# A change to a kernel

A Trainium2 kernel in raw Bass. Each change is traced through the code before it is run; then its result is given, and at the end why.

## The inputs

From the reference program:

~~~python
D_MODEL = 1024
BATCH = 1
SEQ = 256
DEPTH = 2
DEC_BATCH = 8
DEC_SEQ = 8
PAST_LEN = 2048
PAGE_SIZE = 128
N_META = 16
SSD_EXPAND = 2
D_INNER = SSD_EXPAND * D_MODEL
HEAD_DIM = 64
N_HEADS = D_INNER // HEAD_DIM
N_GROUPS = 4
D_STATE = 128
CONV_K = 4
CONV_DIM = D_INNER + 2 * N_GROUPS * D_STATE
CHUNK = 128
POOL_WINDOWS = (2, 4, 8, 16)
N_POOL_GROUPS = 4
POOL_DIM = D_MODEL
POOL_GROUP_DIM = POOL_DIM // N_POOL_GROUPS
MAX_WIN = 16
D_FF = ((8 * D_MODEL // 3 + 127) // 128) * 128
IN_COLS = D_INNER + CONV_DIM + N_HEADS + POOL_DIM + 2 * D_MODEL
EPS = 1e-6
kernel_name = 'hybrid_ssd_pool_macaron_decode_step'
~~~

The reference program's inputs, by name, type and shape:

~~~text
x_prompt: float32 [1, 256, 1024]
x_sample: float32 [8, 8, 1024]
state_ssm: float32 [2, 8, 32, 64, 128]
state_conv: float32 [2, 8, 3, 3072]
state_pool: float32 [2, 8, 15, 1024]
meta_tokens: float32 [16, 1024]
ln_ffn1_pre: float32 [2, 1024]
ln_ffn1_post: float32 [2, 1024]
ffn1_w_in: float32 [2, 1024, 5632]
ffn1_w_out: float32 [2, 2816, 1024]
ln_mix_pre: float32 [2, 1024]
ln_mix_post: float32 [2, 1024]
w_in: float32 [2, 1024, 8224]
conv_w: float32 [2, 4, 3072]
conv_b: float32 [2, 3072]
dt_bias: float32 [2, 32]
a_log: float32 [2, 32]
d_skip: float32 [2, 32]
ssd_norm: float32 [2, 2048]
w_ssd_branch: float32 [2, 2048, 1024]
pool_w: float32 [2, 4, 256, 256]
pool_scale: float32 [2, 1024]
w_pool_branch: float32 [2, 1024, 1024]
w_out: float32 [2, 1024, 1024]
ln_ffn2_pre: float32 [2, 1024]
ln_ffn2_post: float32 [2, 1024]
ffn2_w_in: float32 [2, 1024, 5632]
ffn2_w_out: float32 [2, 2816, 1024]
~~~

## The kernel

This version passes the check below. Parts that the changes do not touch are left out, as marked.

~~~python
from contextlib import ExitStack
import concourse.bass as bass
from concourse import mybir
from concourse.alu_op_type import AluOpType as ALU
ACT = mybir.ActivationFunctionType
F32 = mybir.dt.float32
F32R = mybir.dt.float32r
P = 128
D_MODEL, D_FF, D_INNER, DEPTH = 1024, 2816, 2048, 2
N_HEADS, HEAD_DIM, N_GROUPS, D_STATE = 32, 64, 4, 128
SEQS, STEPS, N_META, SEQ = 8, 8, 16, 256
CONV_K, MAX_WIN = 4, 16
EPS = 1e-6
KD, KF, KI = D_MODEL // P, D_FF // P, D_INNER // P
# ... lines 15 to 20 stand in the diff
CW = SEQS * CSTRIDE + HIST + N_META + SEQ
CP = SEQS * CSTRIDE
PHIST = MAX_WIN - 1
PSTRIDE = STEPS + PHIST
PW = SEQS * PSTRIDE + PHIST + N_META + SEQ
PP = SEQS * PSTRIDE
CKEEP = HIST * (SEQS + 1)
PKEEP = PHIST * (SEQS + 1)
UT = 8
RING = 4
OUT_UNITS = 3
AHEAD = 2
G_F1A, G_F1B, G_MA, G_MB, G_F2A, G_F2B = (KD * i for i in range(6))
G_SSD = 6 * KD
G_D = G_SSD + KI
G_PS = G_D + KI
# ... lines 37 to 40 left out
NPAR = G_AL + N_HEADS
# ... lines 42 to 46 left out
C_ONE = C_LAT0 + P
C_META = C_ONE + P
# ... lines 49 to 51 left out
NCON = C_CNT + 4 * PHIST
N_G = 2 * (2 * KF + KD) + 1 + 2 * N_GROUPS + 2 * KI + 3 * KD + KD + 2 * KD + KD
N_A = 3 * KD
N_B = 2 * KF + KI + 3 * KD
N_HI = N_A + N_B
N_VAL = 2 * KF + KI + 5 * KD
N_GATE = 2 * KF + KI + 2 * KD
# ... lines 59 to 61 left out
N_STAT = 7
N_PBT = 2
ST_F1A, ST_F1B, ST_MA, ST_Y, ST_MB, ST_F2A, ST_F2B = range(N_STAT)
V_F1, V_X1, V_Y = KD, KD + KF, 2 * KD + KF
V_U = V_Y + KI
V_MG, V_X2, V_F2 = V_U + KD, V_U + 2 * KD, V_U + 3 * KD
H_F1, H_X1, H_Y = KD, KD + KF, 2 * KD + KF
H_U = H_Y + KI
H_PW, H_MG, H_X2, H_F2 = (H_U + KD * i for i in range(1, 5))
# ... lines 71 to 74 left out
PHASES = {
    "f1i": (2 * KF, 2 * KF), "f1o": (OUT_UNITS * KD, KD), "dt": (1, 1), "bc": (2 * N_GROUPS, 2 * N_GROUPS),
    "ssd": (2 * KI, 2 * KI), "mix": (4 * KD, 3 * KD), "pw": (len(PW_UNITS), KD),
    "pbr": (2 * KD, 2 * KD), "wo": (KD, KD), "f2i": (2 * KF, 2 * KF), "f2o": (OUT_UNITS * KD, KD),
}
U0, M0 = {}, {}
UNITS = N_M = 0
for _name, (_u, _m) in PHASES.items():
    U0[_name], M0[_name] = UNITS, N_M
    UNITS, N_M = UNITS + _u, N_M + _m
assert N_M == N_G and UNITS % RING == 0 and SEQS == UT
def z_at(t, last):
    return 2 * t + (1 if last else 2)
def slot_of(phase, n):
    return (U0[phase] + n) % RING
def z_bank(last):
    return SB_BANK if last else Z_BANK
TILES_PER_GROUP = KI // N_GROUPS
XS_BANK, Z_BANK = 1, 0
CB_BANK = [(g + 2) % N_GROUPS for g in range(N_GROUPS)]
# ... lines 95 to 100 stand in the diff
    shape[at] = n
    return v.broadcast_to(shape)
def seqs(ap, stride):
    return ap.rearrange("p (b s) -> p b s", s=stride)
def build(nc, x_in, wts, par_in, con_in, own_dram, cst_in, pst_in, ssm_in, y_out, ssm_out, conv_out, pool_out):
    with ExitStack() as ctx:
        def sb(name, shape, dt=F32):
            return ctx.enter_context(nc.sbuf_tensor(name, shape, dt))
        def sem(name):
            return ctx.enter_context(nc.semaphore(name))
        align = 32
        b_at = -(-nc.sbuf_base // align) * align
        bhi = sb("bhi", [P, KF, T], F32R)
        blo = sb("blo", [P, KF, T], F32R)
        tail_at = [b_at + KI * T * 4, b_at + (KF + KI) * T * 4]
        tail = [nc.alloc_sbuf_tensor_at(f"tail{i}", [P, (KF - KI) * T], F32, offset=o) for i, o in enumerate(tail_at)]
        x = sb("x", [P, KD, T])
        ahi = sb("ahi", [P, KD, T], F32R)
        alo = sb("alo", [P, KD, T], F32R)
        wraw = sb("wraw", [P, RING, UT * P])
        whi = sb("whi", [P, RING, UT * P], F32R)
        wlo = sb("wlo", [P, RING, UT * P], F32R)
        fo = sb("fo", [P, KD, T])
        bc = sb("bc", [P, 2 * N_GROUPS, T])
        par = sb("par", [P, DEPTH, NPAR])
        con = sb("con", [P, NCON])
# ... lines 127 to 131 left out
        acc = sb("acc", [P, T])
        rpre = sb("rpre", [P, T])
        rpost = sb("rpost", [P, T])
        t_a = sb("t_a", [P, RING, T])
        t_b = sb("t_b", [P, RING, T])
        sq = sb("sq", [P, RING, T])
# ... lines 138 to 190 left out
        gb = [ctx.enter_context(nc.psum_tensor(f"gb{i}", [P, 512], F32)) for i in range(RING)]
        kb = [ctx.enter_context(nc.psum_tensor(f"kb{i}", [P, 512], F32)) for i in range(4)]
# ... lines 193 to 203 left out
        g_out = sem("gemm_bank_evicted")
        a_done = sem("a_tile_ready")
        b_done = sem("b_tile_ready")
        hi_done = sem("hi_part_ready")
        gate_done = sem("gate_ready")
        val_in = sem("value_ready")
        sum_done = sem("square_of_output_summed")
        sq_done = sem("square_ready")
# ... lines 212 to 220 left out
        x_sum = sem("square_of_x_summed")
# ... lines 222 to 249 left out
        st_landed = sem("states_landed")
        s_ph = sem("pool_history_landed")
        xp_in = sem("conv_input_in_place")
        hist_in = sem("conv_history_in_place")
        cso_done = sem("conv_rows_staged")
        cso_free = [sem(f"conv_rows_stored{i}") for i in range(2)]
        pso_done = sem("pool_rows_staged")
        pso_free = sem("pool_rows_stored")
# ... lines 258 to 263 stand in the diff
        @block.sync
        def _(sp_):
            def unit(u, slot):
                sp_.wait_ge(w_rawfree, u + 1)
                sp_.dma_start(wraw[:, slot, :], wts[u, :, :]).then_inc(w_landed[slot], 16)
            def units(L, u0, u1):
                with sp_.Fori(u0 // RING, u1 // RING) as i:
                    for s in range(RING):
                        unit(L * UNITS + RING * i + s, s)
            for L in range(DEPTH):
# ... lines 274 to 277 left out
            for s in range(AHEAD):
                sp_.wait_ge(w_rawfree, DEPTH * UNITS + s + 1)
                sp_.dma_start(wraw[:, s, :], wts[s, :, :]).then_inc(w_landed[s], 16)
        @block.gpsimd
        def _(pool):
            pool.sem_inc(w_rawfree, RING)
            def lo(u, s):
                pool.wait_ge(w_hi, u + 1)
                pool.tensor_tensor(wlo[:, s, :], wraw[:, s, :], whi[:, s, :].bitcast(F32), ALU.subtract).then_inc(w_lo, 1)
                pool.wait_ge(w_lo, u + 1)
                pool.sem_inc(w_rawfree, 1)
            def ahead(L, u):
                lo(L * UNITS + u + AHEAD, (u + AHEAD) % RING)
            def run(L, u0, u1):
                n = (u1 - u0) // RING
                with pool.Fori(0, n) as i:
                    for s in range(RING):
                        lo(L * UNITS + u0 + AHEAD + RING * i + s, (u0 + AHEAD + s) % RING)
# ... lines 296 to 310 stand in the diff
                    lo(L * UNITS + u + 1 + AHEAD, slot_of("ssd", 2 * q + 1 + AHEAD))
                pool.wait_ge(dec_done, L + 1)
                pool.wait_ge(st_landed, 16 * (L * KI + t) + 16)
                pool.wait_ge(so_free, 16 * (L * KI + t) + 16)
                ds_ = dec[:, 2 * DK:].rearrange("p (b h) -> p b h", b=SEQS)[:, :, bass.ds(2 * t, 2)]
                pool.tensor_tensor(so[:, 0:SEQS * P].rearrange("p (b h d) -> p b h d", b=SEQS, h=2),
                                   st[:, :].rearrange("p (b h d) -> p b h d", b=SEQS, h=2), rep(ds_, HEAD_DIM, 3), ALU.mult).then_inc(st_dec, 1)
                lo(L * UNITS + U0["ssd"] + z_at(t, last) + AHEAD, slot_of("ssd", z_at(q + 2, last) + AHEAD))
            for s in range(AHEAD):
                lo(s, s)
# ... lines 321 to 324 left out
            for L in range(DEPTH):
# ... lines 326 to 334 left out
                run(L, U0["mix"], U0["f2i"])
                sum_x(L, U0["f2i"], 2, S_X2)
                run(L, U0["f2i"] + 2, UNITS)
        @block.scalar
        def _(act):
            act.sem_inc(xbc_done, 1)
            def load_x(half):
                k = slice(KD // 2 * half, KD // 2 * (half + 1))
                act.dma_start(x[:, k, :], x_in[:, k, :]).then_inc(s_x[half], 16)
            load_x(0)
            act.dma_start(par[:, :, :], par_in).then_inc(s_x[0], 16)
            def split(u, slot):
                act.wait_ge(w_free, u + 1)
                act.activation(whi[:, slot, :], wraw[:, slot, :], ACT.Copy).then_inc(w_hi, 1)
            def ahead(L, phase, n, step=0):
                slot = slot_of(phase, n + AHEAD)
                u = L * UNITS + step + (U0[phase] + n + AHEAD)
                at = L * (UNITS // RING * 16) + step * (16 // RING) + (U0[phase] + n + AHEAD - slot) * (16 // RING) + 16
                act.wait_ge(w_landed[slot], at)
                split(u, slot)
            def root(L, n):
                act.wait_ge(stat_full, L * N_STAT + n + 1)
                e = 1 if n in (ST_F1B, ST_F2B) else 0
# ... lines 358 to 398 stand in the diff
                cv = gb[bank][:, 0:CW - HIST]
                act.wait_ge(xp_in, L * NXBC + c + 1)
                act.wait_ge(cso_free[side], L * (NXBC // 2 * 16) + pair * 16 + 16)
                act.activation(seqs(cso[:, side, 0:SEQS * HIST], HIST), seqs(xp[:, 0:CP], CSTRIDE)[:, :, STEPS:CSTRIDE], ACT.Copy)
                act.activation(cso[:, side, SEQS * HIST:CKEEP], xp[:, CW - HIST:CW], ACT.Copy).then_inc(cso_done, 1)
                act.wait_ge(cso_done, L * NXBC + c + 1)
                act.dma_start(conv_out[L * NXBC + c, :, :], cso[:, side, :]).then_inc(cso_free[side], 16)
# ... lines 406 to 408 left out
                bias = par[:, L, bass.ds(G_CB + c, 1)]
                act.activation(seqs(dst[:, 0:SAMPLE], STEPS), seqs(cv[:, 0:CP], CSTRIDE)[:, :, 0:STEPS], ACT.Silu, bias=bias)
                act.activation(dst[:, SAMPLE:T], cv[:, CP:CW - HIST], ACT.Silu, bias=bias).then_inc(xbc_done, 1)
            def head_rows(L, t):
                for h in range(2):
                    ins = act.activation(rx[:, h, :], ss[:, :].bitcast(F32), ACT.Copy, scale=con[:, bass.ds(C_SEL + 2 * t + h, 1)])
                ins.then_inc(rx_done, 1)
            def exp_l(L, t, q):
                act.wait_ge(l_full, L * KI + t + 1)
                act.activation(gb[2][:, :], gb[2][:, :], ACT.Exp)
                n0 = CHUNKS[0][1]
                act.activation(eab[:, q, :], gb[3][:, 2 * n0:2 * n0 + T], ACT.Exp).then_inc(e_exp, 1)
                act.activation(gb[3][0:n0, 0:2 * n0], gb[3][0:n0, 0:2 * n0], ACT.Exp).then_inc(l_exp, 1)
            def ssd_step(L, t, q, pair, rows, last):
                if not last:
                    ahead(L, "ssd", 1 + 2 * q, 2 * t - 2 * q)
                    exp_l(L, t + 1, 1 - q)
                    silu_xbc(L, 2 * N_GROUPS + t + 1, xs[:, 1 - q, :], pair, 1 - q, XS_BANK, rows)
                z = z_at(t, last)
                ahead(L, "ssd", z_at(q, last), 2 * t - 2 * q)
                act.wait_ge(g_out, L * N_G + M0["ssd"] + z + 1 + RING)
                zb = gb[z_bank(last)][:, 0:T]
                act.activation(zb, zb, ACT.Silu).then_inc(gate_done, 1)
                act.wait_ge(val_in, L * N_VAL + V_Y + t + 1)
                act.activation(bhi[:, t, :], zb, ACT.Copy, scale=par[:, L, bass.ds(G_SSD + t, 1)]).then_inc(hi_done, 1)
                act.activation(sq[:, 0, :], zb, ACT.Square).then_inc(sq_done, 1)
                if not last:
# ... lines 436 to 443 left out
            def evict_bt(L, g):
                act.wait_ge(bt_full, L * N_GROUPS + g + 1)
                act.activation(bt[:, g, :, :].rearrange("p c n -> p (c n)"), kb[g % 2][:, 0:3 * P], ACT.Copy).then_inc(bt_free, 1)
            def evict_cb(L, g):
                act.wait_ge(cb_full, L * N_GROUPS + g + 1)
                act.activation(cb[:, g, :], kb[CB_BANK[g]][:, 0:T], ACT.Copy).then_inc(cb_free, 1)
# ... lines 450 to 454 left out
            act.dma_start(con[:, :], con_in).then_inc(s_con, 16)
            act.dma_start(own_in, own_dram).then_inc(s_con, 16)
            act.wait_ge(s_eps, 1)
            for L in range(DEPTH):
# ... lines 459 to 469 left out
                for c in range(2 * N_GROUPS):
                    if c < 2 * N_GROUPS - 1:
                        ahead(L, "dt", c + 3)
                    if c == 1:
                        act.activation(ea[:, :], par[:, L, G_AL:G_AL + N_HEADS], ACT.Exp)
                        act.wait_ge(dt_a, L * 2 + 1)
                        act.activation(sp[:, 2, :], sp[:, 1, :], ACT.Exp, scale=-1.0).then_inc(dt_b, 1)
# ... lines 477 to 479 left out
                    if c == 2 * N_GROUPS - 1:
# ... lines 481 to 483 left out
                        act.activation(dec[:, :], kb[3][:, 0:2 * DK + SEQS * N_HEADS], ACT.Exp).then_inc(dec_done, 1)
# ... lines 485 to 502 left out
                def gate(m, first):
                    ahead(L, "mix", 0, 4 * m)
                    ahead(L, "mix", 1, 4 * m)
                    if first:
                        root(L, ST_Y)
                    ahead(L, "mix", 2, 4 * m)
                    act.wait_ge(g_out, L * N_G + M0["mix"] + 3 * m + 2 + RING)
                    act.activation(t_b[:, 0, :], t_a[:, 0, :], ACT.Sigmoid).then_inc(gate_done, 1)
                    ahead(L, "mix", 3, 4 * m)
# ... lines 512 to 516 left out
                act.wait_ge(g_full, L * N_G + M0["pw"])
                for k in range(KD):
                    act.wait_ge(val_in, L * N_VAL + V_U + k + 1)
                    act.activation(bhi[:, k, :], pooled[:, k, :], ACT.Copy).then_inc(hi_done, 1)
                g = 0
                for n, groups in enumerate(PW_UNITS):
                    ahead(L, "pw", n)
                    for m in range(2 * g, 2 * (g + groups)):
                        act.wait_ge(g_full, L * N_G + M0["pw"] + m + 1)
                        act.activation(bhi[:, KD + m, :], gb[m % RING][:, 0:T], ACT.Copy,
                                       scale=par[:, L, G_PS + m:G_PS + m + 1]).then_inc(hi_done, 1)
                    g += groups
                with act.Fori(0, KD // 2) as i:
                    for j in range(2):
                        ahead(L, "pbr", 2 * j, RING * i)
                        act.wait_ge(g_out, L * N_G + M0["pbr"] + RING * i + 2 * j + 1 + RING)
                        act.activation(t_b[:, 2 * j, :], t_a[:, 2 * j, :], ACT.Sigmoid).then_inc(gate_done, 1)
                        ahead(L, "pbr", 2 * j + 1, RING * i)
                        act.wait_ge(val_in, L * N_VAL + V_MG + 2 * i + j + 1)
                        act.activation(bhi[:, 2 * i + j, :], t_b[:, 2 * j + 1, :], ACT.Copy).then_inc(hi_done, 1)
                out_squares(L, "wo", 1)
                root(L, ST_MB)
                split_x(L, G_F2A, 2, V_X2, "f2i")
                ahead(L, "f2i", 2)
                root(L, ST_F2A)
# ... lines 542 to 552 stand in the diff
            act.wait_ge(so_free, 16 * (DEPTH * KI + 1))
        @block.vector
        def _(dve):
            dve.sem_inc(g_out, RING)
            dve.sem_inc(s_hfree, 1)
            for side in range(2):
                dve.sem_inc(cso_free[side], 16)
            dve.sem_inc(so_free, 16)
# ... lines 561 to 568 left out
            for half in range(2):
                dve.wait_ge(s_x[half], 16 * (2 - half))
                dve.sem_inc(val_in, KD // 2)
            def pcol(L, c):
                return par[:, L, bass.ds(c, 1)]
            def inverse_root(L, n):
                dve.wait_ge(sd_done, L * N_STAT + n + 1)
                dve.reciprocal(rtok[:, 1, :], rtok[:, 0, :]).then_inc(inv_done, 1)
            def inverse(L, n, dst=None, root=True):
                if root:
# ... lines 579 to 602 stand in the diff
                        split_tile(L + ahead, s, *nxt)
                    if s + 1 < KD:
# ... lines 605 to 629 stand in the diff
                dve.wait_ge(cso_done, L * NXBC + c)
                h3 = seqs(xp[:, 0:CP], CSTRIDE)
                raw = gb[bank][:, 0:T]
                dve.tensor_tensor(h3[:, :, HIST:CSTRIDE], seqs(raw[:, 0:SAMPLE], STEPS), seqs(rpre[:, 0:SAMPLE], STEPS), ALU.mult)
                dve.tensor_tensor(xp[:, CP + HIST:CW], raw[:, SAMPLE:T], rpre[:, SAMPLE:T], ALU.mult).then_inc(g_out, 1)
                dve.drain()
                dve.sem_inc(xp_in, 1)
                dve.wait_ge(hist_in, L * NXBC + c + 1)
                n = CW - HIST
                cv = gb[bank][:, 0:n]
                dve.tensor_scalar(cv, xp[:, 0:n], pcol(L, G_CW + CONV_K * c), None, ALU.mult)
                for k in range(1, CONV_K):
                    dve.drain()
                    ins = dve.scalar_tensor_tensor(cv, xp[:, k:k + n], pcol(L, G_CW + CONV_K * c + k), cv, ALU.mult, ALU.add)
                ins.then_inc(cv_in, 1)
            def group_b(g):
                n0 = CHUNKS[0][1]
                dve.tensor_copy(bcur[SAMPLE:n0, 0, :], bt[SAMPLE:n0, g, 0, :])
                dve.tensor_copy(bcur[:, 1:3, :], bt[:, g, 1:3, :]).then_inc(b_ready, 1)
            def group_b_apart(g):
                dve.tensor_tensor(bm[:, :, :], rep(bt[0:SAMPLE, g, 0, :], SEQS, 1), rep(con[0:SAMPLE, C_BLK:C_BLK + SEQS], P, 2),
                                  ALU.mult).then_inc(bm_ready, 1)
            def heads(ap, at=2):
                return rep(ap, HEAD_DIM, 3)
            def times_l(L, t, g):
                dve.wait_ge(l_exp, L * KI + t + 1)
                n0 = CHUNKS[0][1]
                l4, e4 = (v[:, :].rearrange("p (c h i) -> p c h i", c=2, h=2) for v in (lx, gb[2]))
                dve.tensor_tensor(l4, e4, rep(cb[:, g, n0:T].rearrange("p (c i) -> p c i", c=2), 2, 2), ALU.mult)
                dve.tensor_tensor(lx0[0:n0, :, :], gb[3][0:n0, 0:2 * n0].rearrange("p (h i) -> p h i", h=2),
                                  rep(cb[0:n0, g, 0:n0], 2, 1), ALU.mult).then_inc(m_done, 1)
            def times_dt(L, t):
                dve.wait_ge(xt_full, L * KI + t + 1)
                xt = kb[0][:, 0:3 * P].rearrange("p (c h d) -> p c h d", c=3, h=2)
                v = [b[:, :, :].rearrange("p c (h d) -> p c h d", h=2) for b in (xdt, xdec)]
                dve.tensor_tensor(v[0], xt, heads(dt[:, :, bass.ds(2 * t, 2)]), ALU.mult)
                dve.tensor_tensor(v[1], xt, heads(dtd[:, :, bass.ds(2 * t, 2)]), ALU.mult).then_inc(xd_done, 1)
            def ssd_step(L, t, j, g, g_next, last):
                kt, q = L * KI + t, j % 2
                if not last:
                    conv(L, 2 * N_GROUPS + t + 1, M0["ssd"] + 2 * t + 1, XS_BANK)
# ... lines 671 to 683 left out
                dve.scalar_tensor_tensor(t_a[:, 0, :], xs[:, q, :], pcol(L, G_D + t), kb[0][:, 0:T], ALU.mult, ALU.add).then_inc(y_read, 1)
                dve.drain()
                if j == TILES_PER_GROUP - 1 and not last:
# ... lines 687 to 689 left out
                if not last:
                    times_l(L, t + 1, g_next)
                z = M0["ssd"] + z_at(t, last)
                dve.wait_ge(g_full, L * N_G + z + 1)
                zb, yi = gb[z_bank(last)][:, 0:T], kb[1][:, 0:T]
                dve.tensor_tensor(zb, zb, rpre[:, :], ALU.mult).then_inc(g_out, 1)
                dve.wait_ge(e_exp, kt + 1)
                dve.wait_ge(y_full, kt + 1)
                dve.tensor_tensor(yi, yi, eab[:, q, :], ALU.mult)
                dve.drain()
                dve.tensor_tensor(t_a[:, 1, :], yi, t_a[:, 0, :], ALU.add)
                dve.drain()
                dve.wait_ge(gate_done, L * N_GATE + KF + t + 1)
                dve.tensor_tensor(zb, zb, t_a[:, 1, :], ALU.mult).then_inc(val_in, 1)
                if not last:
# ... lines 705 to 707 left out
                for b in range(2):
                    cols = slice(b * 4 * P, (b + 1) * 4 * P)
                    ins = dve.tensor_tensor(so[:, cols], so[:, cols], kb[2 + b][:, :], ALU.add)
                ins.then_inc(so_done, 1)
                dve.wait_ge(hi_done, L * N_HI + H_Y + t + 1)
                dve.wait_ge(sq_done, L * N_SQ + S_Y + t + 1)
                dve.tensor_tensor(acc[:, :], acc[:, :], sq[:, 0, :], ALU.add)
                dve.scalar_tensor_tensor(blo[:, t, :], zb, pcol(L, G_SSD + t), bhi[:, t, :].bitcast(F32),
                                         ALU.mult, ALU.subtract).then_inc(b_done, 1)
                dve.drain()
            for L in range(DEPTH):
                if L == 0:
                    for k in range(KD):
                        split_tile(L, k, G_F1A, 0)
                inverse(L, ST_F1A, rpre)
# ... lines 723 to 729 stand in the diff
                dve.drain()
                dve.sem_inc(dt_raw, 1)
                def dt_1():
                    dve.wait_ge(dt_full, L + 1)
                    for c in range(3):
                        cols = slice(c * N_HEADS, (c + 1) * N_HEADS)
                        dve.tensor_tensor(sp[:, 0, cols], kb[1][:, c * P:c * P + N_HEADS], par[:, L, G_DTB:G_DTB + N_HEADS], ALU.add)
                    dve.drain()
                    dve.scalar_tensor_tensor(sp[:, 1, :], sp[:, 0, :], -1.0, sp[:, 0, :], ALU.mult, ALU.max).then_inc(dt_a, 1)
                def dt_2():
                    dve.wait_ge(dt_b, L * N_PBT + 1)
                    dve.tensor_scalar(sp[:, 3, :], sp[:, 2, :], 1.0, None, ALU.add).then_inc(dt_a, 1)
                    dve.drain()
                    dve.tensor_scalar(sp[:, 5, :], sp[:, 3, :], -1.0, 1e-30, ALU.add, ALU.add)
# ... lines 744 to 746 left out
                def dt_3():
                    dve.wait_ge(dt_b, L * N_PBT + 2)
                    dve.tensor_scalar(sp[:, 5, :], sp[:, 4, :], 1e-30, None, ALU.add)
                    dve.drain()
                    dve.tensor_tensor(sp[:, 1, :], sp[:, 1, :], sp[:, 5, :], ALU.mult)
                    dve.drain()
                    dve.tensor_tensor(sp[:, 1, :], sp[:, 1, :], sp[:, 2, :], ALU.mult)
                    dve.drain()
                    dtf = dt[:, :, :].rearrange("p c h -> p (c h)")
                    dve.scalar_tensor_tensor(dtf, sp[:, 0, :], 0.0, sp[:, 1, :], ALU.max, ALU.add)
                    dve.drain()
                    for c in range(3):
                        ins = dve.scalar_tensor_tensor(a4[:, c, :, :], rep(dt[:, c, :], 4, 1), -1.0, rep(ea[:, :], 4, 1), ALU.mult, ALU.mult)
                    ins.then_inc(a4_done, 1)
                def rows():
                    dve.wait_ge(cum_full, L + 1)
                    cum = kb[2]
                    dve.tensor_copy(ss[0:64, :], cum[0:64, 0:T])
                    dve.tensor_copy(lst[96:128, :], cum[96:128, 0:T])
                    dve.tensor_scalar(lst[64:96, :], cum[64:96, 0:T], -1.0, None, ALU.mult)
# ... lines 767 to 770 left out
                for c in range(2 * N_GROUPS):
                    conv(L, c, M0["bc"] + c, (1 + c) % RING)
# ... lines 773 to 800 left out
                for k in range(KD):
# ... lines 802 to 808 left out
                    dve.tensor_tensor(b[:, PP + PHIST:PW], gb[U_BANK][:, SAMPLE:T], rpre[:, SAMPLE:T], ALU.mult).then_inc(g_out, 1)
# ... lines 810 to 815 left out
                    dve.tensor_tensor(t_a[:, 0, :], gb[GATE_BANK][:, 0:T], rpre[:, :], ALU.mult).then_inc(g_out, 1)
# ... lines 817 to 819 left out
                    for lvl in range(w + 1):
                        step = 1 << lvl
                        dst = win[lvl % 2]
                        dve.tensor_tensor(dst[:, done + step:PW], src[:, done + step:PW], src[:, done:PW - step], ALU.add)
                        dve.drain()
                        src, done = dst, done + step
                    p0 = PP + PHIST
                    dve.tensor_tensor(src[:, p0:p0 + PHIST], src[:, p0:p0 + PHIST], cnt[:, w, :], ALU.mult)
# ... lines 828 to 830 left out
                    dve.scalar_tensor_tensor(seqs(o[:, 0:SAMPLE], STEPS), seqs(src[:, 0:PP], PSTRIDE)[:, :, PHIST:PSTRIDE], inv,
                                             h3[:, :, PHIST:PSTRIDE], ALU.mult, ALU.subtract)
                    dve.scalar_tensor_tensor(o[:, SAMPLE:T], src[:, p0:PW], inv, b[:, p0:PW], ALU.mult, ALU.subtract).then_inc(val_in, 1)
# ... lines 834 to 836 left out
                    dve.tensor_tensor(t_a[:, 1, :], gb[SB_BANK][:, 0:T], rpost[:, :], ALU.mult).then_inc(g_out, 1)
                    dve.drain()
                    dve.wait_ge(gate_done, L * N_GATE + KF + KI + k + 1)
                    dve.tensor_tensor(fo[:, k, :], t_a[:, 1, :], t_b[:, 0, :], ALU.mult)
                    dve.drain()
                for k in range(KD):
                    dve.wait_ge(hi_done, L * N_HI + H_U + k + 1)
                    dve.tensor_tensor(blo[:, k, :], pooled[:, k, :], bhi[:, k, :].bitcast(F32), ALU.subtract).then_inc(b_done, 1)
                dve.sem_inc(s_hfree, 1)
                for m in range(KD):
                    dve.wait_ge(hi_done, L * N_HI + H_PW + m + 1)
                    dve.scalar_tensor_tensor(blo[:, KD + m, :], gb[m % RING][:, 0:T], par[:, L, G_PS + m:G_PS + m + 1],
                                             bhi[:, KD + m, :].bitcast(F32), ALU.mult, ALU.subtract).then_inc(b_done, 1)
                    dve.drain()
                    dve.sem_inc(g_out, 1)
                with dve.Fori(0, KD // 2) as i:
                    for j in range(2):
                        m, r = M0["pbr"] + RING * i + 2 * j, 2 * j
                        dve.wait_ge(g_full, L * N_G + m + 1)
                        dve.tensor_tensor(t_a[:, r, :], gb[r][:, 0:T], rpre[:, :], ALU.mult).then_inc(g_out, 1)
                        dve.wait_ge(gate_done, L * N_GATE + KF + KI + KD + 2 * i + j + 1)
                        dve.wait_ge(g_full, L * N_G + m + 2)
                        dve.tensor_tensor(t_a[:, r + 1, :], gb[r + 1][:, 0:T], t_b[:, r, :], ALU.mult).then_inc(g_out, 1)
                        dve.drain()
                        dve.tensor_tensor(t_b[:, r + 1, :], t_a[:, r + 1, :], fo[:, 2 * i + j, :], ALU.add).then_inc(val_in, 1)
                        dve.wait_ge(hi_done, L * N_HI + H_MG + 2 * i + j + 1)
                        dve.tensor_tensor(blo[:, 2 * i + j, :], t_b[:, r + 1, :], bhi[:, 2 * i + j, :].bitcast(F32),
# ... lines 864 to 911 stand in the diff
                        pe.wait_ge(x_sum, L * N_XSUM + (n + 1) * (KD - 1))
                        mean(L, stat)
                    if k == KD + late - 1:
                        spread(L, stat)
                    todo = [(s, k - late if s == RING - 1 else k) for s in range(RING)]
                    todo = [(s, j) for s, j in todo if 0 <= j < KD]
                    apart = k < KD - 1
                    if apart:
                        pe.wait_ge(hi_done, L * N_HI + h0 + k + 1)
                    elif k < KD:
                        pe.wait_ge(a_done, L * N_A + a0 + k + 1)
                    for s, j in todo:
                        if j == 0:
# ... lines 925 to 948 stand in the diff
                        for s in range(OUT_UNITS):
# ... lines 950 to 956 stand in the diff
            def log_l(L, t):
                n0 = CHUNKS[0][1]
                pe.wait_ge(rx_done, L * KI + t + 1)
                for c in (1, 2):
                    c0, n = CHUNKS[c]
                    dst = gb[2][:, (c - 1) * 2 * P:c * 2 * P]
                    pe.matmul(dst, lst[:, c0:c0 + n], rx[:, :, c0:c0 + n], start=True, stop=False)
                    pe.matmul(dst, identr[:, :], rep(maskr[:, 0:P], 2, 1), start=False, stop=True)
                dst = gb[3][0:n0, 0:2 * n0]
                pe.matmul(dst, lst[:, 0:n0], rx[:, :, 0:n0], start=True, stop=False)
                pe.matmul(dst, identr[0:n0, 0:n0], rep(maskr[0:n0, P:P + n0], 2, 1), start=False, stop=True)
                for h in range(2):
                    ins = pe.matmul(gb[3][:, 2 * n0:2 * n0 + T], halfr[:, h * P:(h + 1) * P], rx[:, h, :], start=h == 0, stop=h == 1)
                ins.then_inc(l_full, 1)
            def x_token_major(L, t, q):
                pe.wait_ge(xbc_done, L * NXBC + 2 * N_GROUPS + t + 2)
                for c, (c0, n) in enumerate(CHUNKS):
                    ins = pe.transpose(kb[0][:, c * P:(c + 1) * P], xs[:, q, c0:c0 + P], cc(C_ID))
                ins.then_inc(xt_full, 1)
            def ssd_step(L, t, q, g, first, last):
                kt = L * KI + t
                n0 = CHUNKS[0][1]
                if not last:
                    pe.wait_ge(g_out, L * N_G + M0["ssd"] + 2 * t + 1 + RING)
                    pe.wait_ge(xbc_done, L * NXBC + 2 * N_GROUPS + t + 2)
                    unit(L, U0["ssd"] + 2 * t + 1, slot_of("ssd", 2 * q + 1), XS_BANK, ahi, alo, 0, True, True)
                else:
                    pe.wait_ge(g_out, L * N_G + M0["ssd"] + 2 * t + 1 + RING)
                    pe.wait_ge(m_done, kt + 1)
                    pe.wait_ge(e_exp, kt + 1)
                    unit(L, U0["ssd"] + z_at(t, last), slot_of("ssd", z_at(q + 2, last)), z_bank(last), ahi, alo, 0, True, True)
                pe.wait_ge(xd_done, kt + 1)
                pe.wait_ge(so_done, kt + 1)
                if first:
                    pe.wait_ge(b_ready, L * N_GROUPS + g + 1)
                for c in range(3):
                    ins = pe.matmul(kb[3][:, c * P:(c + 1) * P], bcur[:, c, :], xdec[:, c, :], start=True, stop=True)
                ins.then_inc(cs_full, 1)
                pe.wait_ge(m_done, kt + 1)
                for c, (c0, n) in enumerate(CHUNKS):
                    for h in range(2):
                        ch = slice(h * HEAD_DIM, (h + 1) * HEAD_DIM)
# ... lines 999 to 1004 left out
                pe.wait_ge(b_done, L * N_B + KF + t)
# ... lines 1006 to 1016 left out
                for c in (1, 2):
                    c0, n = CHUNKS[c]
# ... lines 1019 to 1022 left out
                half = SAMPLE // 2
# ... lines 1024 to 1031 left out
            for L in range(DEPTH):
# ... lines 1033 to 1088 left out
                def mix(k, first):
# ... lines 1090 to 1092 left out
                    if first:
                        pe.wait_ge(b_done, L * N_B + KF + KI)
# ... lines 1095 to 1104 left out
                for n, groups in enumerate(PW_UNITS):
                    for h in range(groups):
                        pe.wait_ge(b_done, L * N_B + KF + KI + 2 * (g + 1))
# ... lines 1108 to 1112 left out
                with pe.Fori(0, KD // 2) as i:
                    for j in range(2):
                        from_a(L, U0["pbr"] + RING * i + 2 * j, 2 * j, M0["pbr"] + RING * i + 2 * j, 2 * j)
                        room(L, M0["pbr"] + RING * i + 2 * j + 1)
                        pe.wait_ge(b_done, L * N_B + KF + KI + 2 * KD)
                        unit(L, U0["pbr"] + RING * i + 2 * j + 1, 2 * j + 1, 2 * j + 1, bhi, blo, KD, True, True)
                with pe.Fori(0, KD // RING) as i:
                    for s in range(RING):
                        pe.wait_ge(b_done, L * N_B + KF + KI + 3 * KD - 1)
                        def last_tile(k):
                            if s == 0 and k == KD - 2:
                                pe.wait_ge(b_done, L * N_B + KF + KI + 3 * KD)
                        room(L, M0["wo"] + RING * i + s)
                        unit(L, U0["wo"] + RING * i + s, s, s, bhi, blo, 0, True, True, behind=last_tile)
                pe.wait_ge(sum_done, L * N_SUM + 2 * KD)
# ... lines 1128 to 1130 left out
def kernel(**inputs):
# ... lines 1132 to 1135 left out
    def tiles(w):
# ... lines 1137 to 1179 left out
    par = np.zeros((P, DEPTH, NPAR), np.float32)
# ... lines 1181 to 1190 left out
    con = np.zeros((P, NCON), np.float32)
# ... lines 1192 to 1194 left out
    before = ar[:, None] <= ar[None, :]
# ... lines 1196 to 1240 left out
~~~

## The check

Each version is built for the chip and then run in the instruction-level simulator with its race detector on. The run must end, and the outputs must be finite and agree with the reference within bounds. A version can fail by a data race, a semaphore race, a deadlock, NaN or inf, wrong values, a read of memory that it has not written, or a refusal by the build. The simulator fills memory that was never written with NaN and refuses most reads of bytes that still belong to an earlier tile.

## Change 1, to the kernel above

~~~diff
--- before.py
+++ after.py
@@ -15,6 +15,8 @@
 SAMPLE = SEQS * STEPS
 T = SAMPLE + N_META + SEQ
 CHUNKS = [(0, SAMPLE + N_META), (SAMPLE + N_META, P), (SAMPLE + N_META + P, P)]
+TOUT = SAMPLE + SEQ
+OUT_CHUNKS = [(0, P), (P, P), (2 * P, TOUT - 2 * P)]
 NXBC = KI + 2 * N_GROUPS
 HIST = CONV_K - 1
 CSTRIDE = STEPS + HIST
@@ -95,6 +97,10 @@
 U_BANK, GATE_BANK, SB_BANK = 1, 2, 3
 SO = SEQS * P + P
 DK = 3 * N_HEADS
+def without_meta(L, stat):
+    return L == DEPTH - 1 and stat in (ST_F2A, ST_F2B)
+def width(L, stat):
+    return TOUT if without_meta(L, stat) else T
 def rep(ap, n, at):
     v = ap.unsqueeze(at)
     shape = list(v.shape)
@@ -258,6 +264,8 @@
         s_out = sem("y_stored")
         def cc(c, n=P, rows=P):
             return con[0:rows, c:c + n]
+        def held(L, stat):
+            return (fo, x) if without_meta(L, stat) else (x, fo)
         def tri(c):
             return (C_TRI0 if c == 0 else C_TRI1)
         block = ctx.enter_context(nc.Block())
@@ -296,15 +304,16 @@
                 for u in range(u0 + n * RING, u1):
                     ahead(L, u)
             def sum_x(L, u, n, s0):
+                w = width(L, (ST_F1A, ST_MA, ST_F2A)[n])
                 ahead(L, u)
                 for k in range(1, KD):
                     pool.wait_ge(sq_done, L * N_SQ + s0 + k + 1)
                     if k == 1:
-                        pool.tensor_tensor(acc[:, :], sq[:, 0, :], sq[:, 1, :], ALU.add).then_inc(x_sum, 1)
+                        pool.tensor_tensor(acc[:, 0:w], sq[:, 0, 0:w], sq[:, 1, 0:w], ALU.add).then_inc(x_sum, 1)
                         ahead(L, u + 1)
                     else:
                         pool.wait_ge(x_sum, L * N_XSUM + n * (KD - 1) + k - 1)
-                        pool.tensor_tensor(acc[:, :], acc[:, :], sq[:, k % RING, :], ALU.add).then_inc(x_sum, 1)
+                        pool.tensor_tensor(acc[:, 0:w], acc[:, 0:w], sq[:, k % RING, 0:w], ALU.add).then_inc(x_sum, 1)
             def ssd_step(L, t, q, last):
                 u = U0["ssd"] + 2 * t
                 if not last:
@@ -358,41 +367,45 @@
                 scale = (4.0 if e else 1.0) / (D_INNER if n == ST_Y else D_MODEL)
                 act.activation(rtok[:, 0, :], kb[1][:, 0:3], ACT.Sqrt, bias=eps[:, e:e + 1], scale=scale).then_inc(sd_done, 1)
             def split_x(L, gain, n, v0, phase):
+                w = width(L, (ST_F1A, ST_MA, ST_F2A)[n])
+                xb = held(L, (ST_F1A, ST_MA, ST_F2A)[n])[0]
                 ahead(L, phase, 0)
                 for k in range(KD):
                     act.wait_ge(val_in, L * N_VAL + v0 + k + 1)
-                    act.activation(ahi[:, k, :], x[:, k, :], ACT.Copy, scale=par[:, L, gain + k:gain + k + 1]).then_inc(hi_done, 1)
+                    act.activation(ahi[:, k, 0:w], xb[:, k, 0:w], ACT.Copy, scale=par[:, L, gain + k:gain + k + 1]).then_inc(hi_done, 1)
                     if k >= RING:
                         act.wait_ge(x_sum, L * N_XSUM + n * (KD - 1) + max(1, k - RING))
-                    act.activation(sq[:, k % RING, :], x[:, k, :], ACT.Square).then_inc(sq_done, 1)
+                    act.activation(sq[:, k % RING, 0:w], xb[:, k, 0:w], ACT.Square).then_inc(sq_done, 1)
                     if k == 1:
                         ahead(L, phase, 1)
             def ffn_in(L, ph_, v0):
                 m0 = M0[ph_]
+                w = width(L, ST_F2A if ph_ == "f2i" else ST_F1A)
                 def group(i, early=None, done=0):
                     for q in range(2):
                         if early is None and done <= 2 * q:
                             ahead(L, ph_, 2 * q, RING * i)
                         act.wait_ge(g_out, L * N_G + m0 + RING * i + 2 * q + 1 + RING)
-                        act.activation(t_b[:, 2 * q, :], t_a[:, 2 * q, :], ACT.Silu).then_inc(gate_done, 1)
+                        act.activation(t_b[:, 2 * q, 0:w], t_a[:, 2 * q, 0:w], ACT.Silu).then_inc(gate_done, 1)
                         if early is None:
                             ahead(L, ph_, 2 * q + 1, RING * i)
                         elif q == 0:
                             ahead(L, ph_, early)
                         act.wait_ge(val_in, L * N_VAL + v0 + 2 * i + q + 1)
-                        act.activation(bhi[:, 2 * i + q, :], t_b[:, 2 * q + 1, :], ACT.Copy).then_inc(hi_done, 1)
+                        act.activation(bhi[:, 2 * i + q, 0:w], t_b[:, 2 * q + 1, 0:w], ACT.Copy).then_inc(hi_done, 1)
                 ahead(L, ph_, 3)
                 group(0, early=RING)
                 group(1, done=1)
                 with act.Fori(2, KF // 2) as i:
                     group(i)
             def out_squares(L, ph_, units):
+                w = width(L, ST_F2B if ph_ == "f2o" else ST_F1B)
                 with act.Fori(0, KD // RING) as i:
                     for j in range(RING):
                         for s in range(units):
                             ahead(L, ph_, units * j + s, RING * units * i)
                         act.wait_ge(g_full, L * N_G + M0[ph_] + RING * i + j + 1)
-                        act.activation(sq[:, j, :], gb[j][:, 0:T], ACT.Square).then_inc(sq_done, 1)
+                        act.activation(sq[:, j, 0:w], gb[j][:, 0:w], ACT.Square).then_inc(sq_done, 1)
             def history(L, c):
                 act.activation(seqs(xp[:, 0:CP], CSTRIDE)[:, :, 0:HIST], seqs(cst[:, c, :], HIST), ACT.Copy).then_inc(hist_in, 1)
             def silu_xbc(L, c, dst, pair, side, bank, more=True):
@@ -542,11 +555,12 @@
                 ffn_in(L, "f2i", V_F2)
                 out_squares(L, "f2o", OUT_UNITS)
                 root(L, ST_F2B)
-            for half in range(2):
-                act.wait_ge(val_in, DEPTH * N_VAL + KD // 2 * (half + 1))
-                k = slice(KD // 2 * half, KD // 2 * (half + 1))
-                act.dma_start(y_out[:, k, :], x[:, k, :]).then_inc(s_out, 16)
-            act.wait_ge(s_out, 32)
+            xb = held(DEPTH - 1, ST_F2B)[0]
+            for k in range(0, KD, 2):
+                act.wait_ge(val_in, DEPTH * N_VAL + k + 2)
+                act.dma_start(y_out[:, k:k + 2, SAMPLE + N_META:T], xb[:, k:k + 2, SAMPLE:TOUT]).then_inc(s_out, 16)
+                act.dma_start(y_out[:, k:k + 2, 0:SAMPLE], xb[:, k:k + 2, 0:SAMPLE]).then_inc(s_out, 16)
+            act.wait_ge(s_out, 16 * KD)
             for side in range(2):
                 act.wait_ge(cso_free[side], 16 * (DEPTH * NXBC // 2 + 1))
             act.wait_ge(pso_free, 16 * DEPTH)
@@ -579,24 +593,34 @@
                     inverse_root(L, n)
                 dve.wait_ge(inv_full, L * N_STAT + n + 1)
                 if dst is not None:
-                    dve.tensor_copy(dst[:, :], kb[0][:, 0:T])
+                    w = width(L, n)
+                    dve.tensor_copy(dst[:, 0:w], kb[0][:, 0:w])
                     dve.drain()
             def clear_acc():
                 dve.memset(acc[:, :], 0.0)
                 dve.drain()
             def split_tile(L, k, gain, h0):
+                stat = {0: ST_F1A, H_X1: ST_MA, H_X2: ST_F2A}[h0]
+                w, xb = width(L, stat), held(L, stat)[0]
                 dve.wait_ge(hi_done, L * N_HI + h0 + k + 1)
-                dve.scalar_tensor_tensor(alo[:, k, :], x[:, k, :], pcol(L, gain + k), ahi[:, k, :].bitcast(F32),
+                dve.scalar_tensor_tensor(alo[:, k, 0:w], xb[:, k, 0:w], pcol(L, gain + k), ahi[:, k, 0:w].bitcast(F32),
                                          ALU.mult, ALU.subtract).then_inc(a_done, 1)
-            def update_x(L, gain, nxt=None, ahead=0):
+            def update_x(L, gain, stat, nxt=None, ahead=0):
+                xb, ob = held(L, stat)
+                w = width(L, stat)
+                apart = stat == ST_MB and without_meta(L, ST_F2A)
                 def step_to(s):
-                    return kb[2 + s % 2][:, 0:T]
+                    return kb[2 + s % 2]
                 def update(s):
-                    dve.scalar_tensor_tensor(step_to(s), fo[:, s, :], pcol(L, gain + s), kb[0][:, 0:T], ALU.mult, ALU.mult)
+                    dve.scalar_tensor_tensor(step_to(s)[:, 0:w], ob[:, s, 0:w], pcol(L, gain + s), kb[0][:, 0:w], ALU.mult, ALU.mult)
                 update(0)
                 dve.drain()
                 for s in range(KD):
-                    dve.tensor_tensor(x[:, s, :], step_to(s), x[:, s, :], ALU.add).then_inc(val_in, 1)
+                    if apart:
+                        dve.tensor_tensor(ob[:, s, 0:SAMPLE], step_to(s)[:, 0:SAMPLE], xb[:, s, 0:SAMPLE], ALU.add)
+                        dve.tensor_tensor(ob[:, s, SAMPLE:TOUT], step_to(s)[:, SAMPLE + N_META:T], xb[:, s, SAMPLE + N_META:T], ALU.add).then_inc(val_in, 1)
+                    else:
+                        dve.tensor_tensor(xb[:, s, 0:w], step_to(s)[:, 0:w], xb[:, s, 0:w], ALU.add).then_inc(val_in, 1)
                     if s + 1 < KD:
                         update(s + 1)
                     if nxt:
@@ -605,25 +629,28 @@
                         dve.drain()
             def ffn_in(L, ph_, h0, gt0):
                 m0 = M0[ph_]
+                w = width(L, ST_F2A if ph_ == "f2i" else ST_F1A)
                 with dve.Fori(0, KF // 2) as i:
                     for q in range(2):
                         for part in range(2):
                             r = 2 * q + part
                             dve.wait_ge(g_full, L * N_G + m0 + RING * i + r + 1)
-                            dve.tensor_tensor(t_a[:, r, :], gb[r][:, 0:T], rpre[:, :], ALU.mult).then_inc(g_out, 1)
+                            dve.tensor_tensor(t_a[:, r, 0:w], gb[r][:, 0:w], rpre[:, 0:w], ALU.mult).then_inc(g_out, 1)
                         dve.drain()
                         dve.wait_ge(gate_done, L * N_GATE + gt0 + 2 * i + q + 1)
-                        dve.tensor_tensor(t_b[:, 2 * q + 1, :], t_a[:, 2 * q + 1, :], t_b[:, 2 * q, :], ALU.mult).then_inc(val_in, 1)
+                        dve.tensor_tensor(t_b[:, 2 * q + 1, 0:w], t_a[:, 2 * q + 1, 0:w], t_b[:, 2 * q, 0:w], ALU.mult).then_inc(val_in, 1)
                         dve.wait_ge(hi_done, L * N_HI + h0 + 2 * i + q + 1)
-                        dve.tensor_tensor(blo[:, 2 * i + q, :], t_b[:, 2 * q + 1, :], bhi[:, 2 * i + q, :].bitcast(F32),
+                        dve.tensor_tensor(blo[:, 2 * i + q, 0:w], t_b[:, 2 * q + 1, 0:w], bhi[:, 2 * i + q, 0:w].bitcast(F32),
                                           ALU.subtract).then_inc(b_done, 1)
             def out_tiles(L, ph_, s0):
+                stat = ST_F2B if ph_ == "f2o" else ST_F1B
+                w, ob = width(L, stat), held(L, stat)[1]
                 clear_acc()
                 with dve.Fori(0, KD // RING) as i:
                     for j in range(RING):
                         dve.wait_ge(sq_done, L * N_SQ + s0 + RING * i + j + 1)
-                        dve.tensor_tensor(acc[:, :], acc[:, :], sq[:, j, :], ALU.add).then_inc(sum_done, 1)
-                        dve.tensor_copy(fo[:, RING * i + j, :], gb[j][:, 0:T]).then_inc(g_out, 1)
+                        dve.tensor_tensor(acc[:, 0:w], acc[:, 0:w], sq[:, j, 0:w], ALU.add).then_inc(sum_done, 1)
+                        dve.tensor_copy(ob[:, RING * i + j, 0:w], gb[j][:, 0:w]).then_inc(g_out, 1)
                         dve.drain()
             def conv(L, c, m, bank):
                 dve.wait_ge(g_full, L * N_G + m + 1)
@@ -723,7 +750,7 @@
                 ffn_in(L, "f1i", H_F1, 0)
                 out_tiles(L, "f1o", S_F1)
                 inverse(L, ST_F1B)
-                update_x(L, G_F1B, (G_MA, H_X1))
+                update_x(L, G_F1B, ST_F1B, (G_MA, H_X1))
                 inverse(L, ST_MA, rpre)
                 dve.wait_ge(g_full, L * N_G + M0["dt"] + 1)
                 dve.tensor_tensor(t_a[:, 0, :], gb[0][:, 0:T], rpre[:, :], ALU.mult).then_inc(g_out, 1)
@@ -864,48 +891,51 @@
                                           ALU.subtract).then_inc(b_done, 1)
                 out_tiles(L, "wo", S_WO)
                 inverse(L, ST_MB)
-                update_x(L, G_MB, (G_F2A, H_X2))
+                update_x(L, G_MB, ST_MB, (G_F2A, H_X2))
                 dve.wait_ge(pso_free, 16 * (L + 1))
                 inverse(L, ST_F2A, rpre)
                 ffn_in(L, "f2i", H_F2, KF + KI + 2 * KD)
                 out_tiles(L, "f2o", S_F2)
                 inverse(L, ST_F2B)
-                update_x(L, G_F2B, (G_F1A, 0) if L + 1 < DEPTH else None, 1)
+                update_x(L, G_F2B, ST_F2B, (G_F1A, 0) if L + 1 < DEPTH else None, 1)
         @block.tensor
         def _(pe):
             pe.sem_inc(w_free, RING - 1)
-            def unit(L, u, slot, bank, hi, lo, k0, first, last, tiles=UT, w0=0, fresh=True, behind=None):
+            def unit(L, u, slot, bank, hi, lo, k0, first, last, tiles=UT, w0=0, fresh=True, behind=None, n=T):
                 if fresh:
                     pe.wait_ge(w_lo, L * UNITS + u + 1)
                 for j in range(tiles):
                     w = slice((w0 + j) * P, (w0 + j + 1) * P)
-                    xh, xl = hi[:, k0 + j, :], lo[:, k0 + j, :]
-                    ins = pe.matmul(gb[bank][:, 0:T], whi[:, slot, w], xh, start=first and j == 0, stop=False)
+                    xh, xl = hi[:, k0 + j, 0:n], lo[:, k0 + j, 0:n]
+                    ins = pe.matmul(gb[bank][:, 0:n], whi[:, slot, w], xh, start=first and j == 0, stop=False)
                     if fresh and j == 0:
                         ins.then_inc(w_free, 1)
-                    pe.matmul(gb[bank][:, 0:T], whi[:, slot, w], xl, start=False, stop=False)
-                    ins = pe.matmul(gb[bank][:, 0:T], wlo[:, slot, w], xh, start=False, stop=last and j == tiles - 1)
+                    pe.matmul(gb[bank][:, 0:n], whi[:, slot, w], xl, start=False, stop=False)
+                    ins = pe.matmul(gb[bank][:, 0:n], wlo[:, slot, w], xh, start=False, stop=last and j == tiles - 1)
                     if last and j == tiles - 1:
                         ins.then_inc(g_full, 1)
                     if behind:
                         behind(j)
             def room(L, m, back=RING):
                 pe.wait_ge(g_out, L * N_G + m + 1 + RING - back)
-            def from_a(L, u, slot, m, bank):
+            def from_a(L, u, slot, m, bank, n=T):
                 room(L, m)
-                unit(L, u, slot, bank, ahi, alo, 0, True, True)
+                unit(L, u, slot, bank, ahi, alo, 0, True, True, n=n)
+            def chunks(L, n):
+                return OUT_CHUNKS if without_meta(L, n) else CHUNKS
             def mean(L, n):
                 pe.wait_ge(consts, 2)
-                for c, (c0, _) in enumerate(CHUNKS):
-                    ins = pe.matmul(kb[1][:, c:c + 1], acc[:, c0:c0 + P], con[:, C_ONE:C_ONE + 1], start=True, stop=True)
+                for c, (c0, w) in enumerate(chunks(L, n)):
+                    ins = pe.matmul(kb[1][0:w, c:c + 1], acc[:, c0:c0 + w], con[:, C_ONE:C_ONE + 1], start=True, stop=True)
                 ins.then_inc(stat_full, 1)
             def spread(L, n):
                 pe.wait_ge(inv_done, L * N_STAT + n + 1)
-                for c, (c0, w) in enumerate(CHUNKS):
+                for c, (c0, w) in enumerate(chunks(L, n)):
                     ins = pe.matmul(kb[0][:, c0:c0 + w], rtok[0:w, 1, c:c + 1].broadcast_to([w, P]), cc(C_ID, w, w), start=True, stop=True)
                 ins.then_inc(inv_full, 1)
             def first_units(L, phase, a0, h0, n, stat):
                 u, m = U0[phase], M0[phase]
+                w_ = width(L, stat)
                 late = 2
                 for k in range(KD + late):
                     if k == KD:
@@ -925,24 +955,24 @@
                             pe.wait_ge(w_lo, L * UNITS + u + s + 1)
                             room(L, m + s)
                         w = slice(j * P, (j + 1) * P)
-                        ins = pe.matmul(gb[s][:, 0:T], whi[:, s, w], ahi[:, j, :], start=j == 0, stop=False)
+                        ins = pe.matmul(gb[s][:, 0:w_], whi[:, s, w], ahi[:, j, 0:w_], start=j == 0, stop=False)
                         if (s, j) == (0, 0) or (s in (1, 2, 3) and j == KD - 1):
                             ins.then_inc(w_free, 1)
-                        pe.matmul(gb[s][:, 0:T], wlo[:, s, w], ahi[:, j, :], start=False, stop=False)
+                        pe.matmul(gb[s][:, 0:w_], wlo[:, s, w], ahi[:, j, 0:w_], start=False, stop=False)
                         if not apart:
-                            ins = pe.matmul(gb[s][:, 0:T], whi[:, s, w], alo[:, j, :], start=False, stop=j == KD - 1)
+                            ins = pe.matmul(gb[s][:, 0:w_], whi[:, s, w], alo[:, j, 0:w_], start=False, stop=j == KD - 1)
                             if j == KD - 1:
                                 ins.then_inc(g_full, 1)
                     if apart:
                         pe.wait_ge(a_done, L * N_A + a0 + k + 1)
                         for s, j in todo:
                             w = slice(j * P, (j + 1) * P)
-                            pe.matmul(gb[s][:, 0:T], whi[:, s, w], alo[:, j, :], start=False, stop=False)
+                            pe.matmul(gb[s][:, 0:w_], whi[:, s, w], alo[:, j, 0:w_], start=False, stop=False)
             def ffn(L, p, a0, h0, b0, n, n_in, n_out):
                 first_units(L, p + "i", a0, h0, n, n_in)
                 with pe.Fori(1, KF // 2) as i:
                     for s in range(RING):
-                        from_a(L, U0[p + "i"] + RING * i + s, s, M0[p + "i"] + RING * i + s, s)
+                        from_a(L, U0[p + "i"] + RING * i + s, s, M0[p + "i"] + RING * i + s, s, width(L, n_in))
                 with pe.Fori(0, KD // RING) as i:
                     for j in range(RING):
                         room(L, M0[p + "o"] + RING * i + j)
@@ -950,7 +980,7 @@
                             c = OUT_UNITS * j + s
                             pe.wait_ge(b_done, L * N_B + b0 + min(KF, UT * (s + 1)))
                             unit(L, U0[p + "o"] + OUT_UNITS * RING * i + c, c % RING, j, bhi, blo, UT * s, s == 0, s == OUT_UNITS - 1,
-                                 min(UT, KF - UT * s))
+                                 min(UT, KF - UT * s), n=width(L, n_out))
                 pe.wait_ge(sum_done, L * N_SUM + (3 if p == "f2" else 1) * KD)
                 mean(L, n_out)
                 spread(L, n_out)
~~~

### Trace

1. Hunks in order.
 - Constants: `TOUT`=64+256=320, `OUT_CHUNKS`=[(0,128),(128,128),(256,64)]. For comparison, `T`=336 and `CHUNKS`=[(0,80),(80,128),(208,128)].
 - `without_meta`, `width` and `held`: width 320 and swapped `fo`/`x` for ST_F2A and ST_F2B of layer 1 only.
 - Pool `sum_x`: `acc` and `sq` columns cut to `w`.
 - ACT `split_x`, `ffn_in`, `out_squares`: widths, and source buffer `xb`. Output: eight DMAs from `xb` on `s_out`.
 - DVE `inverse`, `split_tile`, `update_x`, `ffn_in`, `out_tiles`: widths and swapped buffers. `apart` compacts x into `fo`.
 - PE `unit`, `from_a`, `first_units`, `ffn`: width argument. `mean` writes `kb[1][0:w, c:c+1]` in place of `kb[1][:, c:c+1]`. `spread` uses the new chunks.

2. Does `sum_x` pick the right width? `n` indexes (ST_F1A, ST_MA, ST_F2A), so n=2 in layer 1 gives 320 and everything else gives 336. Semaphore counts are untouched. `split_x` writes `sq[:, k % RING, 0:w]` at the same width from the same `n`, so Pool reads only columns written in this round.

3. `held` at layer 1. At ST_MB `held` gives (x, fo); `apart` is true and `w`=336. `update(0)` reads `ob[:, 0, 0:w]` into `kb[2]`, then drains. Trip s=0 writes `fo[:,0,0:64]` and `fo[:,0,64:320]` from columns 0:64 and 80:336. Then `update(1)` reads `fo[:,1,:]`, a different tile. Can the write of `fo[:,s]` overtake `update(s)`'s read? Update s is issued in trip s-1, whose end carries `dve.drain()`. For s=7 the same drain stands, and `update(8)` is not issued. Closed.

4. The increment of `val_in` sits on the second of the two writes. The first precedes it on the strict FIFO VectorE queue, and ACT's `split_x` waits on that count before reading `xb`=`fo`. Still, does the first write finish when the second reports? VectorE streams through one in-order pipe, and the Trainium skill's VectorE page says the next op does not normally start until the pipe empties. The page's stale-read warning concerns reads by a following VectorE op. `split_tile` reads `fo[:,s]` only after `hi_done`, which follows ACT. No finding.

5. Layer 1 `out_tiles` with "f2o" writes `ob`=`x`, columns 0:320. Is x still wanted? Its last reader is `update_x` at ST_MB, earlier on the same engine. The `split_x` and `split_tile` calls for ST_F2A read `fo`. The final `update_x` reads `ob`=`x` and `kb[0][:,0:320]`, and adds into `fo`, all 320 columns of which step 3 wrote. Consistent.

6. Widths through PE. `from_a(..., s, width(L, n_in))` puts 320 in `n`; `unit` slices `hi`, `lo` and `gb` to 0:n. In "f2o" `bhi` and `blo` hold columns 0:320. A 320-column fp32 output is 1280 bytes, within one 2 KiB bank. `first_units` names its width `w_`, because `w` is a slice there, and uses it in all three matmuls.

7. Output DMAs: k=0,2,4,6, two each, so 8·16=128, and the wait is `16 * KD`=128. For k=6 `val_in` must reach base+8, the same last value as before. Source columns 64:320 go to 80:336, 256 each. `y_out` columns 64:80 stay unwritten; the host code that reads y is left out, so nothing can be concluded from that.

8. `mean`, first call (layer 0, ST_F1A): chunk 0 has w=80, so the matmul writes `kb[1][0:80, 0:1]`. Chunks 1 and 2 write rows 0:128 of columns 1 and 2. The old text used `acc[:, c0:c0 + P]` for every chunk, and so filled all 128 rows of column 0. Who reads? `root`, unchanged: `act.activation(rtok[:, 0, :], kb[1][:, 0:3], ACT.Sqrt, ...)`, all 128 rows of all three columns. Rows 80 to 127 of column 0 therefore come from whatever `kb[1]` held before.

9. Does an earlier write cover them? Among printed lines the writers of `kb[1]` are `mean` itself, the "dt" results read at `kb[1][:, c * P:...]`, and `yi` in the SSD steps, all later than the first `mean`. The start of the kernel prints no write of that bank. Lines 561 to 568 of the DVE prologue are left out and are not guessed at. Could the matmul itself fill the rest of its quadrant? The Trainium skill on PSUM says that, on inactive partitions of a written quadrant, the status bit is set and the data left untouched, so rows 80 to 95 gain no value, and rows 96 to 127 are not touched at all.

10. Does the stray value matter downstream? `inverse_root` takes `rtok[:, 0, :]` whole into `rtok[:, 1, :]`; `spread` then uses `rtok[0:w, 1, c:c+1]`, so 0:80 for chunk 0. The outputs would not take up rows 80 to 127. The fault is thus the read itself, not a wrong number: memory never written, NaN in the simulator, entering a Sqrt.

11. Later calls. After the SSD steps `kb[1]` holds `yi` of either sign, so rows 80:128 of column 0 can be negative and yield a NaN root if the left-out ST_Y call goes through `mean`. In layer 1 at ST_F2A, chunk 2 has w=64, so rows 64:128 of column 2 are also not rewritten. These come after the first call.

12. Ranking. Synchronization, buffer swap and counts close. The read of rows 80 to 127 of `kb[1]` column 0 at the first `root` happens on every schedule, before any other doubtful place. The forecast is a refused read of never-written PSUM there. Two things leave room: an unseen initial fill of the bank, and the NaN possibly being reported as such.

Verdict before the run: it reads memory that it has not written, or goes out of bounds (chance of passing: 17 in 100).

### Result

The version read memory that it had not written, or went out of bounds.

~~~text
RuntimeError: Attempt to read data for psum tensor kb1 (id: 6) accessed memory that's partially uninitialized
~~~

## Trying a fix

Step 8 found it: `kb1` is the bank in which `mean` leaves rows 80 to 127 of column 0 unwritten before `root`. A repair must fill all 128 rows wherever `acc` has columns, so the cure belongs in `mean`; only the 64-column tail needs clipping.

~~~diff
--- before.py
+++ after.py
@@ -927,4 +927,5 @@
                 pe.wait_ge(consts, 2)
                 for c, (c0, w) in enumerate(chunks(L, n)):
+                    w = min(P, width(L, n) - c0)
                     ins = pe.matmul(kb[1][0:w, c:c + 1], acc[:, c0:c0 + w], con[:, C_ONE:C_ONE + 1], start=True, stop=True)
                 ins.then_inc(stat_full, 1)
~~~

With width 336 each of the three matmuls again fills 128 rows, so the first `root` reads written memory. At width 320 the last one writes 64 rows; rows 64 to 127 of column 2 likely keep the non-negative sums of the ST_MB call, which `spread` ignores. The remaining risk is a second fault behind the first, such as columns 64:80 of `y_out`, now unwritten. A pass is likely. Chance of passing: 85 in 100.

The patched version passed the check.

The run confirms that the patch cures the refused read; it gives up only the narrower write of chunk 0, and was not run on a chip. "must fill all 128 rows wherever `acc` has columns" is false: from column 256 `acc` has 80 columns, the patch uses 64, and that passed. Narrowing the reads in `root` and `inverse_root` to written rows is another place. What ST_MB leaves is a guess at left-out lines.

## Why change 1 failed

The deciding rule is the check's: a read such as `root`'s Sqrt that takes in never-written bytes is refused, even where every later reader drops the values. Before the change each matmul of `mean` took `acc[:, c0:c0 + P]`, so the rows written matched the rows that `root` reads, whatever the chunk's real width.

On a chip the stray rows would reach Sqrt and the reciprocal, while `spread` takes `rtok[0:w, 1, c:c + 1]`. By the printed lines only the checker objects.

The trace in hindsight. The forecast was right, and by the right cause. Step 8 decided it, setting the rows written against those that `root` reads; step 10 rightly saw that `spread` drops the extra rows.

Step 6 is false in "uses it in all three matmuls": `first_units` has four matmul statements, two with `ahi` and two with `alo`, and all four use `w_`.

Step 9's list of the writers of `kb[1]` is incomplete. `evict_bt` reads `kb[g % 2]` and `evict_cb` reads `kb[CB_BANK[g]]`, so that bank is also filled for B at g = 1 and 3 and for CB at g = 3. These come in the mixer, after the first `mean`, so the step's conclusion stands. Step 9 also left open an initial fill of the bank in left-out lines; the message, with the repair that passed, settles that it did not cover those rows. Step 12's doubt about a NaN report is settled too.

Of step 11's later calls, each `mean` in the patched version rewrites column 0 whole. Column 2 still keeps old rows 64 to 127 at ST_F2A and ST_F2B of layer 1, and that passed.

To carry over. When a change narrows a write, such as a matmul's output partitions, check for every call, the unaltered layers included, that all the bytes an unchanged reader takes have been written by then, in that call or in an earlier one.
